# A change to a kernel

A Trainium2 kernel in Tile for eight cores. Each change is traced through the code before it is run; then its result is given, and at the end why.

## The inputs

From the reference program:

~~~python
D_MODEL = 2048
BATCH = 1
SEQ = 256
DEPTH = 1
D_MIX = D_MODEL
CONV_CH = D_MIX // 4
CONV_WIDTH = 31
MLSTM_HEADS = 4
MLSTM_DH = D_MIX // 8
MLSTM_CH = MLSTM_HEADS * MLSTM_DH
QK_CONV_WIDTH = 4
MLSTM_CHUNK = 128
GM_GROUPS = 4
GM_CH = D_MIX // 4
GM_GROUP_CH = GM_CH // GM_GROUPS
GM_CHUNK = 128
D_FF = 4 * D_MODEL
EPS = 1e-6
IN_SIZES = (CONV_CH, CONV_CH,
            MLSTM_CH, MLSTM_CH, MLSTM_CH, MLSTM_CH,
            MLSTM_HEADS, MLSTM_HEADS,
            GM_CH, GM_CH)
N_IN = sum(IN_SIZES)
IN_SPLITS = tuple(int(s) for s in np.cumsum(IN_SIZES)[:-1])
kernel_name = "hybrid_conv_mlstm_gmlp_trunk"
_first_inputs = setup_float32
_narrow_inputs = setup_float32
~~~

The reference program's inputs, by name, type and shape, before any split over the cores:

~~~text
x: bfloat16 [1, 256, 2048]
ln_mix_g: bfloat16 [1, 2048]
w_in: bfloat16 [1, 2048, 6152]
conv_w: bfloat16 [1, 31, 512]
conv_b: bfloat16 [1, 512]
conv_norm_g: bfloat16 [1, 512]
conv_norm_b: bfloat16 [1, 512]
qk_conv_w: bfloat16 [1, 4, 2048]
qk_conv_b: bfloat16 [1, 2048]
igate_b: bfloat16 [1, 4]
fgate_b: bfloat16 [1, 4]
mlstm_norm_g: bfloat16 [1, 1024]
gm_norm_g: bfloat16 [1, 512]
gm_norm_b: bfloat16 [1, 512]
gm_w: bfloat16 [1, 4, 128, 128]
gm_b: bfloat16 [1, 4, 128]
w_out: bfloat16 [1, 2048, 2048]
ln_mlp_g: bfloat16 [1, 2048]
w_up: bfloat16 [1, 2048, 8192]
w_down: bfloat16 [1, 8192, 2048]
final_g: bfloat16 [2048]
~~~

## The kernel

This version passes the check below. Parts that the changes do not touch are left out, as marked.

~~~python
import numpy as np
import ml_dtypes
from concourse import mybir, bass
from concourse.engine_type import EngineType
from concourse.libnrt import ArmIdentity
from concourse.replica_groups import get_dma_mask_from_physical
BF = mybir.dt.bfloat16
F32 = mybir.dt.float32
A = mybir.AluOpType
ACTF = mybir.ActivationFunctionType
A3 = ("core_a", "core_b", "hbm")
A2 = ("core_a", "core_b")
H2 = ("core_b", "hbm")
G8 = [list(range(8))]
EPS = 1e-6
def input_shard_spec():
    return {
        "x": (None, None, "core_a"),
        "ln_mix_g": (None, "core_a"),
        "w_in": (None, "core_a", None),
        "conv_w": (None, None, A3),
        "conv_b": (None, A3),
        "conv_norm_g": (None, A3),
        "conv_norm_b": (None, A3),
        "igate_b": (None, H2),
        "fgate_b": (None, H2),
        "mlstm_norm_g": (None, H2),
        "gm_norm_g": (None, A3),
        "gm_norm_b": (None, A3),
        "gm_w": (None, A2, None, None),
        "gm_b": (None, A2, None),
        "w_out": (None, None, A3),
        "ln_mlp_g": (None, A3),
        "w_up": (None, None, A3),
        "w_down": (None, A3, None),
    }
_CORES = {}
def _core(logical):
    if not _CORES:
        for k in range(128):
            a = ArmIdentity(k, n=128)
            _CORES[a.logical] = a.pa
    return _CORES[logical]
def _tables():
    p = np.arange(128)
    ident = np.eye(128, dtype=np.float32)
    triu = (p[:, None] <= p[None, :]).astype(np.float32)
    e64 = (p[:, None] % 64 == np.arange(64)[None, :]).astype(np.float32)
    blk = (p[:, None] % 16 == p[None, :] % 16).astype(np.float32)
    gsel = (p[:, None] == p[None, :] // 16).astype(np.float32)
    taps = np.zeros((128, 32), np.float32)
    for i in range(16):
        if i:
            taps[2 * i - 1, i] = 0.5
        taps[2 * i, 16 + i] = 0.5
    sel_g = np.zeros((128, 32), np.float32)
    sel_c = np.zeros((128, 132), np.float32)
    for q in range(128):
        ty, c = q // 16 % 4, q % 16
        if ty >= 2:
            sel_g[q, (ty - 2) * 16 + c] = 1.0
        else:
            sel_c[q, 3 + ty * 64 + 4 * c] = 1.0
    flags = np.zeros((8, 146), np.float32)
    for r in range(8):
        flags[r, r // 4] = 1.0
        for s in range(8):
            if s % 4 == r % 4:
                flags[r, 2 + s] = 1.0
                gm = flags[r, 18:146].reshape(2, 2, 4, 8)
                gm[:, :, r % 4, s] = 1.0
    flags[:, 10:18] = flags[:, 2:10]
    tb = np.concatenate([ident, e64, triu * 0.5, gsel, blk, taps, sel_g, sel_c], axis=1).astype(ml_dtypes.bfloat16)
    return tb, flags
def kernel(tc, ins, outs):
    nc = tc.nc
    out = outs[0]
    tb_np, fl_np = _tables()
    tb_d = nc.inline_tensor(tb_np, name="tab_bf")
    fl_d = nc.inline_tensor(fl_np, name="tab_flags")
    ET = mybir.EngineType
    with tc.sbuf_pool(name="sb", bufs=1) as sb, tc.psum_pool(name="pp", bufs=8) as pp:
        def S(shape, dt, name):
            return sb.tile(shape, dt, name=name)
        def PS():
            return pp.tile([128, 512], F32, name="ps")
        V, ACT, PE, POOL, SP = nc.vector, nc.scalar, nc.tensor, nc.gpsimd, nc.sync
        ss_r = S([128, 8, 2], F32, "ss_r")
# ... lines 89 to 94 left out
        st_r = S([128, 8, 24], F32, "st_r")
        ac_r = S([128, 8, 256], BF, "ac_r")
        hb_r = [S([128, 8, 128], BF, f"hb_r{b}") for b in range(2)]
        xg_r = [S([128, 8, 128], BF, f"xg_r{t}") for t in range(2)] + [S([128, 8, 256], BF, "xg_r2")]
        xo_r = [S([128, 256], BF, f"xo_r{t}") for t in range(2)]
        cuts = [[(0, 4)], [(0, 1), (1, 2), (2, 3), (3, 3.5), (3.5, 3.75), (3.75, 4)]]
        dz_r = [[S([128, int((b - a) * 512)], BF, f"dz_r{t}_{i}") for i, (a, b) in enumerate(cuts[t])] for t in range(2)]
        fo_r = [[S([128, 2, 256], BF, f"fo_r{t}_{h}") for h in range(4)] for t in range(2)]
        shared = [ss_r, gz_r, q_r, k_r, v_r, o_r, st_r, ac_r] + hb_r + cx_r + xg_r + xo_r + sum(dz_r + fo_r, [])
        with tc.collective(replica_groups=G8, shared_outs=[t[:] for t in shared], sems=28) as cc, \
                tc.manual_schedule(engines={ET.PE, ET.Activation, ET.DVE, ET.SP, ET.Pool}):
            sem_i = [0]
            def pair(*xs):
                sems = [cc.sems[sem_i[0] + n] for n in range(len(xs))]
                sem_i[0] += len(xs)
                for arm in tc.SwitchCoreId([EngineType.Pool], n=128):
                    me = arm.logical
                    peer = _core(me - me % 8 + ((me % 8) ^ 4))
                    for sem, (dst, src) in zip(sems, xs):
                        cc.remote_dma(dst, src, remote_sem=sem, pid=peer.pnc, routing_id=peer.rid,
                                      dma_engine_mask=get_dma_mask_from_physical(arm.pa.phys, peer.phys))
                for sem, (dst, src) in zip(sems, xs):
                    cc.wait_inc(sem, 8, acquire=[dst])
            open_sem = {}
            def bcast(dst, src, group=None, last=True, **kw):
                if group not in open_sem:
                    open_sem[group] = [cc.sems[sem_i[0]], 0, []]
                    sem_i[0] += 1
                g = open_sem[group]
                g[1] += cc.remote_dma_broadcast_einops(dst, src, remote_sem=g[0], **kw)
                g[2].append(dst)
                if last:
                    cc.wait_inc(g[0], g[1], acquire=g[2])
                    del open_sem[group]
            AG = "R p f -> S p R f"
            SYNC = mybir.DependencyInfo(mybir.DependencyClass.Sync, mybir.DependencyReason.DATA)
            flight = []
            def wload(dst, src, after=None, depth=4):
                i = SP.dma_start(out=dst, in_=src)
                if len(flight) >= depth:
                    tc.add_manual_dep(i.ins, flight[-depth].ins.name, SYNC, reason="bounded prefetch")
                if after is not None:
                    tc.add_manual_dep(i.ins, after.ins.name, SYNC, reason="prefetch behind an exchange")
                flight.append(i)
            tb = S([128, 772], BF, "tb")
            lrow = S([8, 128], BF, "lrow")
            xt = S([128, 2, 1024], BF, "xt")
            ACT.dma_start(out=tb[:, 0:128], in_=tb_d[:, 0:128])
            SP.dma_start(out=xt[:, 0, :], in_=ins["x"][0][0:128, :])
            ACT.dma_start(out=xt[:, 1, :], in_=ins["x"][0][128:256, :])
            ACT.dma_start(out=lrow[:], in_=ins["ln_mix_g"][0].rearrange("(a p) -> a p", p=128))
            ACT.preload_act_table_set("natural_log_exp_and_others")
            ident = tb[:, 0:128]
            e64 = tb[:, 128:192]
            trih = tb[:, 192:320]
            gsel = tb[0:8, 320:448]
            blk_b = tb[:, 448:576]
            taps = tb[0:31, 576:608]
            sel_g = tb[:, 608:640]
            sel_c = tb[:, 640:772]
            w_in = ins["w_in"][0]
            wgt = S([128, 8, 8], BF, "wgt")
            wx = S([128, 8, 512], BF, "wx")
            wq = S([128, 8, 256], BF, "wq")
            wk = S([128, 8, 256], BF, "wk")
            wv = S([128, 8, 256], BF, "wv")
            wo = S([128, 8, 256], BF, "wo")
            pid = nc.sync.partition_id()
            head = (pid & 3).with_bounds(max_val=3)
            def pieces(dst, off, n):
                src = w_in[:, bass.ds(off, n)].rearrange("(j p) c -> p j c", p=128)
                if n == 256:
                    return [(dst[:, b * 4:b * 4 + 4, :], src[:, b * 4:b * 4 + 4, :]) for b in range(2)]
                return [(dst, src)]
            fl = S([128, 146], F32, "fl")
            qkr = S([5, 2, 256], BF, "qkr")
            cwr = S([31, 64], BF, "cwr")
            gb = S([128, 2], BF, "gb")
            brow = S([1, 64], BF, "brow")
            gmw = S([128, 128], BF, "gmw")
            prow = S([3, 128], BF, "prow")
            lnp = S([128, 4, 64], BF, "lnp")
            mg = S([128, 256], BF, "mg")
            small = [
                (gb[:, 0:1], ins["igate_b"][0:1, :].broadcast_to([128, 1])),
                (gb[:, 1:2], ins["fgate_b"][0:1, :].broadcast_to([128, 1])),
                (brow[:], ins["conv_b"][0:1, :]),
                (gmw[:], ins["gm_w"][0, 0]),
                (prow[0:1, :], ins["gm_b"][0]),
            ] + [(lnp[:, q, :], ins[n][0:1, :].broadcast_to([128, 64]))
                 for q, n in ((2, "gm_norm_g"), (3, "gm_norm_b"), (0, "conv_norm_g"), (1, "conv_norm_b"))] + [
                (mg[:], ins["mlstm_norm_g"][0:1, :].broadcast_to([128, 256])),
                (prow[1:3, :], ins["ln_mlp_g"][0].rearrange("(a p) -> a p", p=128)),
            ]
            big = (pieces(wk[:], 2048 + head * 256, 256) + pieces(wv[:], 3072 + head * 256, 256)
                   + pieces(wo[:], 4096 + head * 256, 256))
            wxs = w_in[:, bass.ds(((pid & 3) * 512 + ((pid >> 1) & 1) * 4104).with_bounds(max_val=5640), 512)].rearrange("(j p) c -> p j c", p=128)
            for b in range(4):
                wload(wx[:, b * 2:b * 2 + 2, :], wxs[:, b * 2:b * 2 + 2, :])
            SP.dma_start(out=tb[:, 128:772], in_=tb_d[:, 128:772])
            SP.dma_start(out=fl[:], in_=fl_d[bass.ds(pid, 1), :].broadcast_to([128, 146]))
            for d_, s_ in [
                (qkr[0:4], ins["qk_conv_w"][0].rearrange("t (s f) -> t s f", s=2)[:, :, bass.ds(head * 256, 256)]),
                (qkr[4:5],
                 ins["qk_conv_b"].rearrange("o (s f) -> o s f", s=2)[:, :, bass.ds(head * 256, 256)]),
                (cwr[:], ins["conv_w"][0]),
            ]:
                SP.dma_start(out=d_, in_=s_)
            SP.dma_start(out=wgt[:], in_=w_in[:, 5120:5128].rearrange("(j p) c -> p j c", p=128))
            for p_ in pieces(wq[:], 1024 + head * 256, 256):
                wload(*p_)
            for n, p_ in enumerate(big):
                for d_, s_ in small[n * 2:n * 2 + 2]:
                    SP.dma_start(out=d_, in_=s_)
                wload(*p_)
            for d_, s_ in small[len(big) * 2:]:
                SP.dma_start(out=d_, in_=s_)
            wup = [S([128, 8, 1024], BF, f"wup{m}") for m in range(2)]
            wu = ins["w_up"][0].rearrange("(e m p) f -> m p e f", m=2, p=128)
            def load_up(grp, m, after=None, bs=range(4)):
                for b in bs:
                    wload(wup[m][:, b * 2:b * 2 + 2, grp * 512:grp * 512 + 512], wu[m][:, b * 2:b * 2 + 2, grp * 512:grp * 512 + 512], after=after)
            wdn = S([128, 8, 2048], BF, "wdn")
            wd = ins["w_down"][0].rearrange("(j p) c -> p j c", p=128)
            def load_down(n):
                for b in range(4):
                    wload(wdn[:, b * 2:b * 2 + 2, n * 512:n * 512 + 512], wd[:, b * 2:b * 2 + 2, n * 512:n * 512 + 512])
            ones_w = S([128, 512], BF, "ones_w")
            V.memset(ones_w[:], 0.0)
            eps_c = S([128, 1], F32, "eps_c")
            V.memset(eps_c[:], EPS)
            ones_f = S([128, 128], F32, "ones_f")
            V.memset(ones_f[:], 1.0)
            ones_b = S([1, 256], BF, "ones_b")
            V.memset(ones_b[:], 1.0)
            one_col = S([128, 1], BF, "one_col")
            V.memset(one_col[:], 1.0)
            eps4 = S([128, 4], F32, "eps4")
            V.memset(eps4[:, 0:2], EPS)
# ... lines 234 to 239 left out
            POOL.memset(none_c[:], -1.0)
            sel = S([128, 240], BF, "sel")
            POOL.memset(sel[:], 0.0)
            zero_r = S([128, 256], F32, "zero_r")
            POOL.memset(zero_r[:], 0.0)
            abuf = S([128, 288], BF, "abuf")
            POOL.memset(abuf[:, 0:32], 0.0)
            POOL.memset(abuf[:, 287:288], 0.0)
            q_s = S([128, 2, 260], BF, "q_s")
            rhB = S([128, 260], F32, "rhB")
            kz = S([128, 2, 260], BF, "kz")
            POOL.memset(q_s[:, :, 0:4], 0.0)
            POOL.memset(rhB[:, 0:4], 0.0)
            POOL.memset(kz[:, :, 0:4], 0.0)
            tf = S([128, 384], F32, "tf")
            ident_f, triu_f, blk_f = tf[:, 0:128], tf[:, 128:256], tf[:, 256:384]
            POOL.tensor_copy(out=ident_f, in_=ident)
            POOL.tensor_scalar(out=triu_f, in0=trih, scalar1=2.0, scalar2=None, op0=A.mult)
            POOL.tensor_copy(out=blk_f, in_=blk_b)
            hg = (nc.gpsimd.partition_id() >> 2).with_bounds(max_val=1)
            hv = (nc.vector.partition_id() >> 2).with_bounds(max_val=1)
            hq = (hv * 128).with_bounds(max_val=128)
            def warm(n):
                pw_ = PS()
                for _ in range(n):
                    PE.matmul(pw_[:], lhsT=ones_w[:, 0:128], rhs=ones_w[:], start=True, stop=True)
            warm(5)
            ssp = S([128, 2], F32, "ssp")
            junk = S([128, 1024], BF, "junk")
            lng = S([128, 8], F32, "lng")
            xT = S([128, 8, 256], BF, "xT")
            parts = [(0, 0, 4), (0, 4, 8), (1, 0, 4), (1, 4, 8)]
            pts = []
            for t, k0, k1 in parts:
                if len(pts) == 2:
                    pl = PS()[:].bitcast(BF)
                    PE.transpose(pl[:, 0:8], lrow[:], ident[0:8, 0:8])
                    V.tensor_copy(out=lng[:], in_=pl[:, 0:8])
                pt = PS()[:].bitcast(BF).rearrange("p (k f) -> p k f", k=8)
                pts.append(pt)
                for k in range(k0, k1):
                    PE.transpose(pt[:, k, :], xt[:, t, k * 128:k * 128 + 128], ident)
            for (t, k0, k1), pt in zip(parts, pts):
                if (t, k0) == (0, 4):
                    for k in range(4, 8):
                        ACT.activation(out=xT[:, k, 0:128], in_=pt[:, k, :], func=ACTF.Copy, scale=lng[:, k:k + 1])
                else:
                    V.tensor_tensor(out=xT[:, k0:k1, t * 128:t * 128 + 128], in0=pt[:, k0:k1, :], in1=lng[:, k0:k1].unsqueeze(2).broadcast_to([128, k1 - k0, 128]), op=A.mult)
            ACT.activation(out=junk[:], in_=xt[:, 0, :], func=ACTF.Square, accum_out=ssp[:, 0:1])
            ACT.activation(out=junk[:], in_=xt[:, 1, :], func=ACTF.Square, accum_out=ssp[:, 1:2])
            bcast(ss_r[:], ssp[:], repeat=AG)
            mk = S([128, 256], F32, "mk")
            mk_t = S([128, 128], F32, "mk_t")
# ... lines 293 to 297 left out
            def chan(w, m, p):
                for k in range(8):
                    PE.matmul(p[:, 0:256], lhsT=w[:, k, m * 128:m * 128 + 128], rhs=xT[:, k, :], start=(k == 0), stop=(k == 7))
            def tok(w, t, p):
                for k in range(8):
                    PE.matmul(p[:, 0:256], lhsT=xT[:, k, t * 128:t * 128 + 128], rhs=w[:, k, :], start=(k == 0), stop=(k == 7))
            def qkconv(z, n, N):
                p = PS()
                for m in range(2):
                    for j in range(4):
                        PE.matmul(p[:, m * N:m * N + N], lhsT=qkd[:, (n * 2 + m) * 4 + j, :], rhs=z[:, m, 1 + j:1 + j + N], start=(j == 0), stop=(j == 3))
                return p
# ... lines 310 to 313 left out
            def conv_in(t, b, k):
                PE.matmul(px[b][:, t * 128:t * 128 + 128], lhsT=wxv[:, k, b], rhs=xT[:, k, t * 128:t * 128 + 128], start=(t == 0 and k == 0), stop=(t == 1 and k == 7))
            for t, k2 in ((0, 0), (0, 1), (1, 0), (0, 2), (1, 1), (0, 3)):
                for b in range(4):
                    for k in range(k2 * 2, k2 * 2 + 2):
                        conv_in(t, b, k)
            for b in range(4):
                for k in range(4, 8):
                    conv_in(1, b, k)
                if b % 2:
                    ACT.copy(out=xs[:, b, :], in_=px[b][:, 0:256])
                    bcast(cx_r[b // 2][:].rearrange("p b n -> p (b n)"), xs[:, b - 1:b + 1, :].rearrange("p b n -> p (b n)"), rearrange="R (S t) n -> S (R t) n", group="cx", last=b == 3)
                else:
                    V.tensor_copy(out=xs[:, b, :], in_=px[b][:, 0:256])
            sst = S([128, 2], F32, "sst")
# ... lines 329 to 349 left out
            for t in range(2):
                V.tensor_scalar(out=gz[:, t, :], in0=pGt[:, t * 8:t * 8 + 8], scalar1=rh[:, t:t + 1], scalar2=None, op0=A.mult)
            bcast(gz_r[:], gz[:].rearrange("p t c -> p (t c)"), repeat=AG)
            pc = S([128, 32], BF, "pc")
            pc32 = S([128, 4, 5], F32, "pc32")
# ... lines 355 to 361 left out
            def diag(n):
                V.tensor_tensor(out=qkd[:, n * 4:n * 4 + 4, :], in0=ident.unsqueeze(1).broadcast_to([128, 4, 128]),
                                in1=pc32[:, n, 0:4].unsqueeze(2).broadcast_to([128, 4, 128]), op=A.mult)
            def adiag(n):
                for c in range(n * 4, n * 4 + 4):
                    ACT.activation(out=qkd[:, c, :], in_=ident, func=ACTF.Copy, scale=pc32[:, n, c % 4:c % 4 + 1])
            diag(0)
            diag(1)
            pq_ = [PS(), PS()]
            chan(wq, 0, pq_[0])
            chan(wq, 1, pq_[1])
            pr = PS()
            for t in range(2):
                PE.matmul(pr[:, t * 128:t * 128 + 128], lhsT=ones_f[:].bitcast(mybir.dt.float32r), rhs=dgr[:, t, :].bitcast(mybir.dt.float32r), start=True, stop=True)
            ACT.copy(out=q_s[:, 0, 4:260], in_=pq_[0][:, 0:256])
            adiag(2)
            ACT.copy(out=q_s[:, 1, 4:260], in_=pq_[1][:, 0:256])
            ACT.copy(out=rhB[:, 4:260], in_=pr[:, 0:256])
            gbf = S([128, 2], F32, "gbf")
            V.tensor_copy(out=gbf[:], in_=gb[:])
# ... lines 382 to 417 left out
            pB = PS()
            PE.matmul(pB[:, 0:2], lhsT=triu_f, rhs=lf[:], start=True, stop=False)
            PE.matmul(pB[:, 1:2], lhsT=ones_f[:], rhs=lf[:, 0:1], start=False, stop=True)
            zz = S([128, 2, 128], F32, "zz")
            for t in range(2):
# ... lines 423 to 425 left out
            V.scalar_tensor_tensor(out=x2[:], in0=x2[:], scalar=1.0 / 0.044715, in1=zz[:], op0=A.add, op1=A.mult)
            ACT.copy(out=k_s[:, 0, :], in_=pk_[0][:, 0:256])
            ks = ACT.copy(out=k_s[:, 1, :], in_=pk_[1][:, 0:256])
            ACT.activation(out=x2[:], in_=x2[:], func=ACTF.Tanh, scale=0.044715 * 0.7978845608028654)
            pair((k_r[:], k_s[:]))
            w_out = ins["w_out"][0]
            wo_ac = S([128, 8, 256], BF, "wo_ac")
            wo_hb = S([128, 8, 256], BF, "wo_hb")
            wload(wo_ac[0:64], w_out[0:512, :].rearrange("(r p) c -> p r c", p=64), after=ks)
            wload(wo_ac[64:128], w_out[1536:2048, :].rearrange("(r p) c -> p r c", p=64))
            x_own = S([128, 2, 256], BF, "x_own")
            SP.dma_start(out=x_own[:], in_=ins["x"][0][:, bass.ds(head * 256, 256)].rearrange("(t p) c -> p t c", p=128))
            for b in range(2):
                wload(wo_hb[:, b * 4:b * 4 + 4, :], w_out[512 + b * 512:1024 + b * 512, :].rearrange("(j p) c -> p j c", p=128))
            fgr = S([8, 256], BF, "fgr")
            SP.dma_start(out=fgr[:], in_=ins["final_g"].rearrange("(g c) -> g c", g=8))
            adiag(3)
            mgh = S([128, 256], BF, "mgh")
# ... lines 444 to 454 left out
            qsel = S([128, 2, 132], BF, "qsel")
            V.tensor_tensor(out=qsum[:], in0=q_s[:, :, bass.ds(hq, 132)], in1=q_r[:, :, bass.ds(hq, 132)], op=A.add)
            V.tensor_tensor(out=qsel[:], in0=qsum[:], in1=rhB[:, bass.ds(hq, 132)].unsqueeze(1).broadcast_to([128, 2, 132]), op=A.mult)
            u = S([128, 2], F32, "u")
            V.tensor_tensor(out=u[:], in0=li[:], in1=pB[:, 0:2], op=A.subtract)
# ... lines 460 to 465 left out
            for t in range(2):
                for n in range(16):
                    PE.matmul(pV[:, t * 64:t * 64 + 64], lhsT=abuf[:, t * 128 + 1 + 2 * n:t * 128 + 1 + 2 * n + 128],
                              rhs=cvd[:, n, :], start=(n == 0), stop=False)
                PE.matmul(pV[:, t * 64:t * 64 + 64], lhsT=ones_b[0:1, 0:128], rhs=brow[:], start=False, stop=True)
            pq = qkconv(qsel, 0, 128)
            pg = PS()[:].bitcast(BF)
# ... lines 473 to 478 left out
            for t in range(2):
                bs = V.bn_stats(out=st[:, t * 6:t * 6 + 6], in_=pV[:, t * 64:t * 64 + 64])
            load_up(0, 0, after=bs)
            bcast(st_r[:], st[:], repeat=AG)
            V.tensor_tensor(out=kz[:, :, 4:260], in0=ksum[:], in1=rhB[:, 4:260].unsqueeze(1).broadcast_to([128, 2, 256]), op=A.mult)
            pU = PS()
# ... lines 485 to 487 left out
            def silu_in(p, n, N, name, zb):
                th = S([128, 2, N], BF, name + "th")
                for m in range(2):
                    c = n * 2 + m
                    ACT.activation(out=th[:, m, :], in_=p[:, m * N:m * N + N], func=ACTF.Tanh, scale=0.5, bias=bhalf[:, c:c + 1])
                    ACT.activation(out=zb[:, m, :], in_=p[:, m * N:m * N + N], func=ACTF.Identity, bias=pc32[:, c, 4:5])
                return th, zb
# ... lines 495 to 516 left out
            for t in range(2):
                V.scalar_tensor_tensor(out=Parg[:, t, :], in0=Mb[:, bass.ds(hq, 128)], scalar=u[:, t:t + 1], in1=mk[:, t * 128:t * 128 + 128], op0=A.subtract, op1=A.max)
            Pm = S([128, 2, 128], F32, "Pm")
            ACT.activation(out=Pm[:], in_=Parg[:], func=ACTF.Exp, scale=-1.0)
            kT = S([128, 2, 256], BF, "kT")
            V.scalar_tensor_tensor(out=kT[:, 0, :], in0=kth[:, 0, :], scalar=1.0, in1=kzb[:, 0, :], op0=A.add, op1=A.mult)
            mcol = S([128, 1], F32, "mcol")
            V.scalar_tensor_tensor(out=mk_t[:], in0=Mb[:, bass.ds(hq, 128)], scalar=1.0, in1=ident_f, op0=A.mult, op1=A.mult, accum_out=mcol[:])
            V.scalar_tensor_tensor(out=kT[:, 1, :], in0=kth[:, 1, :], scalar=1.0, in1=kzb[:, 1, :], op0=A.add, op1=A.mult)
            nmr = S([128, 4], F32, "nmr")
# ... lines 527 to 547 left out
            at_ = V.scalar_tensor_tensor(out=At[:].rearrange("p t n -> p (t n)"), in0=pS[:, 0:256], scalar=1.0 / 64, in1=Pm[:].rearrange("p t n -> p (t n)"), op0=A.mult, op1=A.mult)
            load_up(0, 1, after=at_, bs=(0, 1))
            POOL.tensor_tensor(out=gn[:], in0=gn[:], in1=lnp[:, 2:3, :].broadcast_to([128, 2, 64]), op=A.mult)
            V.scalar_tensor_tensor(out=mcol[:], in0=pB[:, bass.ds(hv, 1)], scalar=mcol[:], in1=m40[:], op0=A.add, op1=A.max)
            flo = S([128, 1], F32, "flo")
            ACT.activation(out=flo[:], in_=mcol[:], func=ACTF.Exp, scale=-1.0)
# ... lines 554 to 562 left out
            for n, vv in enumerate((v_s, v_r)):
                for t in range(2):
                    PE.matmul(pN[:, 0:256], lhsT=At[:, t, :], rhs=vv[:, t, :], start=(n == 0 and t == 0), stop=(n == 1 and t == 1))
            pSp = PS()
            PE.matmul(pSp[:, 0:128], lhsT=gwT[:], rhs=gnb[:].rearrange("p t n -> p (t n)"), start=True, stop=True)
# ... lines 568 to 578 left out
            pX1 = PS()
            pX = [[PS()[:, 0:128] for t in range(2)], [pX1[:, t * 128:t * 128 + 128] for t in range(2)]]
            for m in range(2):
                for t in range(2):
                    PE.matmul(pX[m][t], lhsT=x_own[:, t, m * 128:m * 128 + 128], rhs=ident, start=(m == 0 or t == 0), stop=False)
            osum = S([128, 256], F32, "osum")
            POOL.tensor_tensor(out=osum[:], in0=o_s[:, bass.ds(hg, 1), :].rearrange("p a c -> p (a c)"), in1=o_r[:, bass.ds(hg, 1), :].rearrange("p a c -> p (a c)"), op=A.add)
            pA = PS()[:].bitcast(BF)
            for t in range(2):
# ... lines 588 to 590 left out
            POOL.tensor_tensor(out=fac[:], in0=d2[:], in1=nhalf[:, 0:1], op=A.pow)
            bcast(ac_r[:], acT[:], repeat=AG)
            warm(4)
            tho = S([128, 256], F32, "tho")
            ACT.activation(out=tho[:], in_=osum[:], func=ACTF.Tanh, scale=0.5)
            V.scalar_tensor_tensor(out=tho[:], in0=tho[:], scalar=1.0, in1=mgh[:], op0=A.add, op1=A.mult)
            hb = S([128, 256], BF, "hb")
            for b in range(2):
                V.scalar_tensor_tensor(out=hb[:, b * 128:b * 128 + 128], in0=pN[:, b * 128:b * 128 + 128], scalar=fac[:], in1=tho[:, b * 128:b * 128 + 128], op0=A.mult, op1=A.mult)
            POOL.tensor_copy(out=sel[:, 112:128], in_=blk_b[:, 0:16])
            pH = PS()[:].bitcast(BF)
            hbT = S([128, 256], BF, "hbT")
            def ac_part(m, t):
                for r in range(8):
                    i = PE.matmul(pX[m][t], lhsT=wo_ac[:, r, m * 128:m * 128 + 128], rhs=ac_r[:, r, t * 128:t * 128 + 128], start=False, stop=False)
                    first = i if r == 0 else first
                return first
            def hb_part(m, t, b):
                for i in range(4):
                    PE.matmul(pX[m][t], lhsT=wo_hb[:, i * 2 + b, m * 128:m * 128 + 128], rhs=hb_r[b][:, t * 4 + i, :], start=False, stop=(b == 1 and i == 3 and (m == 0 or t == 1)))
            for b in range(2):
                PE.transpose(pH[:, b * 128:b * 128 + 128], hb[:, b * 128:b * 128 + 128], ident)
                V.tensor_copy(out=hbT[:, b * 128:b * 128 + 128], in_=pH[:, b * 128:b * 128 + 128])
                bcast(hb_r[b][:], hbT[:, b * 128:b * 128 + 128], repeat=AG)
            pf = PS()
            PE.matmul(pf[:, 0:256], lhsT=gsel, rhs=fgr[:], start=True, stop=True)
            fg = S([128, 256], BF, "fg")
            V.tensor_copy(out=fg[:], in_=pf[:, 0:256])
            x1T = S([128, 2, 256], BF, "x1T")
            x1g = S([128, 2, 256], BF, "x1g")
            mm = ac_part(0, 0)
            load_up(0, 1, after=mm, bs=(2, 3))
            ac_part(0, 1)
            hb_part(0, 0, 0)
            hb_part(0, 1, 0)
            for t in range(2):
                hb_part(0, t, 1)
                ACT.activation(out=x1g[:, 0, t * 128:t * 128 + 128], in_=pX[0][t], func=ACTF.Copy, scale=lnm[:, 1:2])
                bcast(xg_r[t][:], x1g[:, 0, t * 128:t * 128 + 128], repeat=AG)
            for t in range(2):
                ac_part(1, t)
                hb_part(1, t, 0)
                hb_part(1, t, 1)
            last = ACT.activation(out=x1g[:, 1, :], in_=pX1[:, 0:256], func=ACTF.Copy, scale=lnm[:, 2:3])
            bcast(xg_r[2][:], x1g[:, 1, :], repeat=AG)
            for t in range(2):
                V.tensor_copy(out=x1T[:, 0, t * 128:t * 128 + 128], in_=pX[0][t])
            V.tensor_copy(out=x1T[:, 1, :], in_=pX1[:, 0:256])
            def rowsum(src, name):
                sq = S([128, 1], F32, "sq" + name)
                ACT.activation(out=junk[:, 0:256], in_=src, func=ACTF.Square, accum_out=sq[:])
                return sq
            def rowfac(sq, name, p):
                pqs = PS()
                PE.matmul(pqs[:, 0:1], lhsT=blk_f.bitcast(mybir.dt.float32r), rhs=sq[:].bitcast(mybir.dt.float32r), start=True, stop=True)
                v = S([128, 1], F32, "v" + name)
                V.tensor_scalar(out=v[:], in0=pqs[:, 0:1], scalar1=1.0 / 2048, scalar2=EPS, op0=A.mult, op1=A.add)
                r = S([128, 1], F32, "r" + name)
                POOL.tensor_tensor(out=r[:], in0=v[:], in1=p, op=A.pow)
                return r
            load_up(1, 0, after=last)
            load_up(1, 1)
            for n in range(4):
# ... lines 654 to 656 left out
            sqa = []
            for grp in range(2):
                pU4 = [PS() for _ in range(4)]
                for m in range(2):
                    if grp == 0 and m == 1:
                        pT = PS()[:].bitcast(BF).rearrange("p (t c) -> p t c", t=4)
                        for t in range(2):
# ... lines 664 to 667 left out
                        for t in range(2):
                            bcast(xo_r[t][:], x1k[:, t, :], rearrange="R (S t) c -> S (R t) c", group="xo", last=t == 1)
                    if grp == 1 and m == 1:
                        r2.append(rowfac(sqa[0], "a0", none_c[:]))
                    def up(f, t, N):
                        ff = grp * 4 + f
                        for e in range(8):
                            rhs = xg_r[t // 128][:, e, :] if N == 128 else xg_r[2][:, e, :]
                            PE.matmul(pU4[f][:, t:t + N], lhsT=wup[m][:, e, ff * 128:ff * 128 + 128], rhs=rhs,
                                      start=(m == 0 and e == 0 and t == 0), stop=(m == 1 and e == 7))
                    if m == 0:
                        for t in range(2):
                            for f in range(4):
                                up(f, t * 128, 128)
                    else:
                        for f in range(4):
                            up(f, 0, 256)
                for f in range(4):
                    rl = S([128, 256], BF, f"rl{f}")
                    ACT.activation(out=rl[:], in_=pU4[f][:, 0:256], func=ACTF.Relu)
                    V.tensor_tensor(out=hm[:, grp * 4 + f, :], in0=rl[:], in1=rl[:], op=A.mult)
                sqa.append(rowsum(xo_r[grp][:], f"a{grp}"))
            ACT.preload_act_table_set("natural_log_exp_and_others")
            dzs = [wq[:].rearrange("p g c -> p (g c)"), wk[:].rearrange("p g c -> p (g c)")]
            fin = [S([128, 256], BF, f"fin{t}") for t in range(2)]
            pz = [None, None]
            def down(t, a, b, mid=None):
                c0, c1 = int(a * 512), int(b * 512)
                pd = PS()
                for j in range(8):
                    if j == 4 and mid:
                        mid()
                    PE.matmul(pd[:, 0:c1 - c0], lhsT=hm[:, j, t * 128:t * 128 + 128], rhs=wdn[:, j, c0:c1], start=(j == 0), stop=(j == 7))
                dst = dzs[t][:, c0:c1]
                if (c0 // 256) % 4 in (2, 6) or a == 3.5:
                    ACT.copy(out=dst, in_=pd[:, 0:c1 - c0])
                else:
                    V.tensor_copy(out=dst, in_=pd[:, 0:c1 - c0])
                for i, (p, q) in enumerate(cuts[t]):
                    if q == b:
                        if t:
                            bcast(dz_r[t][i][:], dzs[t][:, int(p * 512):c1], rearrange="R (S t) c -> S (R t) c", group="dz" if i < 3 else f"dz{i}", last=i >= 2)
                        else:
                            bcast(dz_r[t][i][:].rearrange("p (r c) -> p r c", r=8), wq[:], rearrange="R (S t) g c -> S (g t) R c")
            pzh = []
            def reduce(g, h):
                if not pzh:
                    pzh.extend([PS(), PS()])
                for i, (a, b) in enumerate(cuts[1]):
                    o = int(g * 256 + h * 128 - a * 512)
                    if 0 <= o < (b - a) * 512:
                        PE.matmul(pzh[h][:, 0:128], lhsT=sel[:, 112 - g * 16:240 - g * 16], rhs=dz_r[1][i][:, o:o + 128], start=(g == 0), stop=(g == 7))
            def resid():
                zsum = S([128, 256], F32, "zsum")
                V.tensor_reduce(out=zsum[:], in_=dz_r[0][0][:].rearrange("p (r c) -> p c r", r=8), axis=mybir.AxisListType.X, op=A.add)
                x2f = S([128, 256], F32, "x2f")
                V.scalar_tensor_tensor(out=x2f[:], in0=zsum[:], scalar=r2[0][:], in1=xo_r[0][:], op0=A.mult, op1=A.add)
                return x2f, rowsum(x2f[:], "b0")
            def rowrs(t, sqs):
                pqs = PS()
                for n, sq in enumerate(sqs):
                    PE.matmul(pqs[:, 0:1], lhsT=blk_f.bitcast(mybir.dt.float32r), rhs=sq[:].bitcast(mybir.dt.float32r), start=(n == 0), stop=(n == len(sqs) - 1))
                rs = S([128, 1], F32, f"rs{t}")
                ACT.activation(out=rs[:], in_=pqs[:, 0:1], func=ACTF.Ln, scale=1.0 / 2048, bias=eps_c[:])
                ACT.activation(out=rs[:], in_=rs[:], func=ACTF.Exp, scale=-0.5)
                return rs
            def finish0(x2f, sq):
                rs = rowrs(0, [sq])
                V.scalar_tensor_tensor(out=fin[0][:], in0=x2f[:], scalar=rs[:], in1=fg[:], op0=A.mult, op1=A.mult)
            def finish1():
                sqs = []
                x2h = [S([128, 128], F32, f"x2h{h}") for h in range(2)]
                cs = [slice(h * 128, h * 128 + 128) for h in range(2)]
                for h in range(2):
                    reduce(6, h)
                    reduce(7, h)
                    sqs.append(S([128, 1], F32, f"sqb1{h}"))
                    V.scalar_tensor_tensor(out=x2h[h][:], in0=pzh[h][:, 0:128], scalar=r2[1][:], in1=xo_r[1][:, cs[h]], op0=A.mult, op1=A.add)
                    if h:
                        V.scalar_tensor_tensor(out=zero_r[:, cs[h]], in0=x2h[h][:], scalar=1.0, in1=x2h[h][:], op0=A.mult, op1=A.mult, accum_out=sqs[h][:])
                    else:
                        ACT.activation(out=junk[:, 0:128], in_=x2h[h][:], func=ACTF.Square, accum_out=sqs[h][:])
                for h in range(2):
                    V.tensor_tensor(out=x2h[h][:], in0=x2h[h][:], in1=fg[:, cs[h]], op=A.mult)
                rs = rowrs(1, sqs)
                ACT.activation(out=fin[1][:, cs[0]], in_=x2h[0][:], func=ACTF.Copy, scale=rs[:])
                V.tensor_scalar(out=fin[1][:, cs[1]], in0=x2h[1][:], scalar1=rs[:], scalar2=None, op0=A.mult)
            def send(t, i):
                bcast(fo_r[t][i][:], fin[t][i * 32:i * 32 + 32, :].rearrange_multi_partition("(g t) c -> g t c", g=2), repeat="R g t c -> S (R t) g c")
                eng_q.append((ACT if t and i % 2 == 0 else SP, out[0][t * 128:t * 128 + 128, i * 512:i * 512 + 512], fo_r[t][i][:].rearrange("p g c -> p (g c)")))
            eng_q = []
            down(0, 0, 1)
            down(0, 1, 2)
            r2.append(rowfac(sqa[1], "a1", none_c[:]))
            for n in range(2, 4):
                down(0, n, n + 1)
            down(1, 0, 1)
            down(1, 1, 2)
            x2a = resid()
            down(1, 2, 3)
            down(1, 3, 3.5, mid=lambda: finish0(*x2a))
            send(0, 0)
            down(1, 3.5, 3.75)
            down(1, 3.75, 4)
            for i in range(1, 4):
                send(0, i)
            for h in range(2):
# ... lines 775 to 777 left out
            for i in range(4):
                send(1, i)
            for eng, o, i in eng_q:
                eng.dma_start(out=o, in_=i)
~~~

## The check

Each version is built for the chip and then run in the instruction-level simulator with its race detector on. The run must end, and the outputs must be finite and agree with the reference within bounds. A version can fail by a data race, a semaphore race, a deadlock, NaN or inf, wrong values, a read of memory that it has not written, or a refusal by the build. The simulator fills memory that was never written with NaN and refuses most reads of bytes that still belong to an earlier tile. Tile gives a tile its slot at its first write; tiles of one tag take their slots in the order in which the code first writes them, while other ready work may be reordered; a deadlock over slots is found when the kernel is built. The race detector takes semaphore waits and drains, with what follows from them, as order. Queue order serves between TensorE's matmuls and transposes, except in the row-tile case below; on another engine it does not order a compute instruction's write after an earlier compute instruction's read, whatever the distance. It also counts as data races, when nothing orders them, two engines on one PSUM bank and 32-partition quadrant, reads included; two matmuls from different row tiles of one tiling mode into one bank and quadrant; and two Pool instructions in which different Q7 cores both read or both write the same 16 partitions, the cores being counted from each operand's start partition. A wait on an engine's compute instruction covers its earlier compute instructions. Most reads of SBUF or PSUM bytes last written under another tensor's name are refused, padding included.

## Change 1, to the kernel above

~~~diff
--- before.py
+++ after.py
@@ -10,27 +10,27 @@
 ACTF = mybir.ActivationFunctionType
 A3 = ("core_a", "core_b", "hbm")
 A2 = ("core_a", "core_b")
-H2 = ("core_b", "hbm")
+O3 = ("hbm", "core_a", "core_b")
 G8 = [list(range(8))]
 EPS = 1e-6
 def input_shard_spec():
     return {
-        "x": (None, None, "core_a"),
-        "ln_mix_g": (None, "core_a"),
-        "w_in": (None, "core_a", None),
+        "x": (None, None, "hbm"),
+        "ln_mix_g": (None, "hbm"),
+        "w_in": (None, "hbm", None),
         "conv_w": (None, None, A3),
         "conv_b": (None, A3),
         "conv_norm_g": (None, A3),
         "conv_norm_b": (None, A3),
-        "igate_b": (None, H2),
-        "fgate_b": (None, H2),
-        "mlstm_norm_g": (None, H2),
+        "igate_b": (None, A2),
+        "fgate_b": (None, A2),
+        "mlstm_norm_g": (None, A2),
         "gm_norm_g": (None, A3),
         "gm_norm_b": (None, A3),
         "gm_w": (None, A2, None, None),
         "gm_b": (None, A2, None),
-        "w_out": (None, None, A3),
-        "ln_mlp_g": (None, A3),
+        "w_out": (None, None, O3),
+        "ln_mlp_g": (None, O3),
         "w_up": (None, None, A3),
         "w_down": (None, A3, None),
     }
@@ -47,7 +47,7 @@
     triu = (p[:, None] <= p[None, :]).astype(np.float32)
     e64 = (p[:, None] % 64 == np.arange(64)[None, :]).astype(np.float32)
     blk = (p[:, None] % 16 == p[None, :] % 16).astype(np.float32)
-    gsel = (p[:, None] == p[None, :] // 16).astype(np.float32)
+    gsel = (p[:, None] == p[None, :] // 32 + p[None, :] // 16 % 2 * 4).astype(np.float32)
     taps = np.zeros((128, 32), np.float32)
     for i in range(16):
         if i:
@@ -56,19 +56,19 @@
     sel_g = np.zeros((128, 32), np.float32)
     sel_c = np.zeros((128, 132), np.float32)
     for q in range(128):
-        ty, c = q // 16 % 4, q % 16
+        ty, c = q // 32, q % 16
         if ty >= 2:
             sel_g[q, (ty - 2) * 16 + c] = 1.0
         else:
             sel_c[q, 3 + ty * 64 + 4 * c] = 1.0
     flags = np.zeros((8, 146), np.float32)
     for r in range(8):
-        flags[r, r // 4] = 1.0
+        flags[r, r % 2] = 1.0
         for s in range(8):
-            if s % 4 == r % 4:
+            if s // 2 == r // 2:
                 flags[r, 2 + s] = 1.0
                 gm = flags[r, 18:146].reshape(2, 2, 4, 8)
-                gm[:, :, r % 4, s] = 1.0
+                gm[:, :, r // 2, s] = 1.0
     flags[:, 10:18] = flags[:, 2:10]
     tb = np.concatenate([ident, e64, triu * 0.5, gsel, blk, taps, sel_g, sel_c], axis=1).astype(ml_dtypes.bfloat16)
     return tb, flags
@@ -109,7 +109,7 @@
                 sem_i[0] += len(xs)
                 for arm in tc.SwitchCoreId([EngineType.Pool], n=128):
                     me = arm.logical
-                    peer = _core(me - me % 8 + ((me % 8) ^ 4))
+                    peer = _core(me - me % 8 + ((me % 8) ^ 1))
                     for sem, (dst, src) in zip(sems, xs):
                         cc.remote_dma(dst, src, remote_sem=sem, pid=peer.pnc, routing_id=peer.rid,
                                       dma_engine_mask=get_dma_mask_from_physical(arm.pa.phys, peer.phys))
@@ -160,7 +160,7 @@
             wv = S([128, 8, 256], BF, "wv")
             wo = S([128, 8, 256], BF, "wo")
             pid = nc.sync.partition_id()
-            head = (pid & 3).with_bounds(max_val=3)
+            head = (pid >> 1).with_bounds(max_val=3)
             def pieces(dst, off, n):
                 src = w_in[:, bass.ds(off, n)].rearrange("(j p) c -> p j c", p=128)
                 if n == 256:
@@ -188,7 +188,7 @@
             ]
             big = (pieces(wk[:], 2048 + head * 256, 256) + pieces(wv[:], 3072 + head * 256, 256)
                    + pieces(wo[:], 4096 + head * 256, 256))
-            wxs = w_in[:, bass.ds(((pid & 3) * 512 + ((pid >> 1) & 1) * 4104).with_bounds(max_val=5640), 512)].rearrange("(j p) c -> p j c", p=128)
+            wxs = w_in[:, bass.ds(((pid >> 1) * 512 + ((pid >> 2) & 1) * 4104).with_bounds(max_val=5640), 512)].rearrange("(j p) c -> p j c", p=128)
             for b in range(4):
                 wload(wx[:, b * 2:b * 2 + 2, :], wxs[:, b * 2:b * 2 + 2, :])
             SP.dma_start(out=tb[:, 128:772], in_=tb_d[:, 128:772])
@@ -210,10 +210,10 @@
             for d_, s_ in small[len(big) * 2:]:
                 SP.dma_start(out=d_, in_=s_)
             wup = [S([128, 8, 1024], BF, f"wup{m}") for m in range(2)]
-            wu = ins["w_up"][0].rearrange("(e m p) f -> m p e f", m=2, p=128)
+            wu = ins["w_up"][0].rearrange("(h q m p) f -> m p q h f", h=2, m=2, p=128)
             def load_up(grp, m, after=None, bs=range(4)):
                 for b in bs:
-                    wload(wup[m][:, b * 2:b * 2 + 2, grp * 512:grp * 512 + 512], wu[m][:, b * 2:b * 2 + 2, grp * 512:grp * 512 + 512], after=after)
+                    wload(wup[m][:, b * 2:b * 2 + 2, grp * 512:grp * 512 + 512], wu[m][:, b, :, grp * 512:grp * 512 + 512], after=after)
             wdn = S([128, 8, 2048], BF, "wdn")
             wd = ins["w_down"][0].rearrange("(j p) c -> p j c", p=128)
             def load_down(n):
@@ -256,8 +256,8 @@
             POOL.tensor_copy(out=ident_f, in_=ident)
             POOL.tensor_scalar(out=triu_f, in0=trih, scalar1=2.0, scalar2=None, op0=A.mult)
             POOL.tensor_copy(out=blk_f, in_=blk_b)
-            hg = (nc.gpsimd.partition_id() >> 2).with_bounds(max_val=1)
-            hv = (nc.vector.partition_id() >> 2).with_bounds(max_val=1)
+            hg = (nc.gpsimd.partition_id() & 1).with_bounds(max_val=1)
+            hv = (nc.vector.partition_id() & 1).with_bounds(max_val=1)
             hq = (hv * 128).with_bounds(max_val=128)
             def warm(n):
                 pw_ = PS()
@@ -607,7 +607,7 @@
                 return first
             def hb_part(m, t, b):
                 for i in range(4):
-                    PE.matmul(pX[m][t], lhsT=wo_hb[:, i * 2 + b, m * 128:m * 128 + 128], rhs=hb_r[b][:, t * 4 + i, :], start=False, stop=(b == 1 and i == 3 and (m == 0 or t == 1)))
+                    PE.matmul(pX[m][t], lhsT=wo_hb[:, i * 2 + b, m * 128:m * 128 + 128], rhs=hb_r[b][:, i * 2 + t, :], start=False, stop=(b == 1 and i == 3 and (m == 0 or t == 1)))
             for b in range(2):
                 PE.transpose(pH[:, b * 128:b * 128 + 128], hb[:, b * 128:b * 128 + 128], ident)
                 V.tensor_copy(out=hbT[:, b * 128:b * 128 + 128], in_=pH[:, b * 128:b * 128 + 128])
@@ -698,11 +698,14 @@
                     if j == 4 and mid:
                         mid()
                     PE.matmul(pd[:, 0:c1 - c0], lhsT=hm[:, j, t * 128:t * 128 + 128], rhs=wdn[:, j, c0:c1], start=(j == 0), stop=(j == 7))
-                dst = dzs[t][:, c0:c1]
+                dst, src = dzs[t][:, c0:c1], pd[:, 0:c1 - c0]
+                if t == 0:
+                    g0 = c0 // 256 % 4 * 2 + c0 // 1024
+                    dst, src = wq[:, g0:g0 + 3:2, :], src.rearrange("p (g c) -> p g c", g=2)
                 if (c0 // 256) % 4 in (2, 6) or a == 3.5:
-                    ACT.copy(out=dst, in_=pd[:, 0:c1 - c0])
+                    ACT.copy(out=dst, in_=src)
                 else:
-                    V.tensor_copy(out=dst, in_=pd[:, 0:c1 - c0])
+                    V.tensor_copy(out=dst, in_=src)
                 for i, (p, q) in enumerate(cuts[t]):
                     if q == b:
                         if t:
@@ -711,12 +714,13 @@
                             bcast(dz_r[t][i][:].rearrange("p (r c) -> p r c", r=8), wq[:], rearrange="R (S t) g c -> S (g t) R c")
             pzh = []
             def reduce(g, h):
+                slot = g % 4 * 2 + g // 4
                 if not pzh:
                     pzh.extend([PS(), PS()])
                 for i, (a, b) in enumerate(cuts[1]):
                     o = int(g * 256 + h * 128 - a * 512)
                     if 0 <= o < (b - a) * 512:
-                        PE.matmul(pzh[h][:, 0:128], lhsT=sel[:, 112 - g * 16:240 - g * 16], rhs=dz_r[1][i][:, o:o + 128], start=(g == 0), stop=(g == 7))
+                        PE.matmul(pzh[h][:, 0:128], lhsT=sel[:, 112 - slot * 16:240 - slot * 16], rhs=dz_r[1][i][:, o:o + 128], start=(g == 0), stop=(g == 7))
             def resid():
                 zsum = S([128, 256], F32, "zsum")
                 V.tensor_reduce(out=zsum[:], in_=dz_r[0][0][:].rearrange("p (r c) -> p c r", r=8), axis=mybir.AxisListType.X, op=A.add)
@@ -754,7 +758,7 @@
                 V.tensor_scalar(out=fin[1][:, cs[1]], in0=x2h[1][:], scalar1=rs[:], scalar2=None, op0=A.mult)
             def send(t, i):
                 bcast(fo_r[t][i][:], fin[t][i * 32:i * 32 + 32, :].rearrange_multi_partition("(g t) c -> g t c", g=2), repeat="R g t c -> S (R t) g c")
-                eng_q.append((ACT if t and i % 2 == 0 else SP, out[0][t * 128:t * 128 + 128, i * 512:i * 512 + 512], fo_r[t][i][:].rearrange("p g c -> p (g c)")))
+                eng_q.append((ACT if t and i % 2 == 0 else SP, out[0][t * 128:t * 128 + 128, :].rearrange("p (h q c) -> p q h c", h=2, q=4)[:, i], fo_r[t][i][:]))
             eng_q = []
             down(0, 0, 1)
             down(0, 1, 2)
~~~

### Trace

1. The diff in order.
 - Specs: `x`, `ln_mix_g`, `w_in` are cut by `hbm`. The gate biases and `mlstm_norm_g` go from `H2` to `A2`. `w_out`, `ln_mlp_g` go from `A3` to `O3 = ("hbm","core_a","core_b")`.
 - Tables: `gsel`, `ty`, `flags`.
 - `pair`: peer `^ 4` becomes `^ 1`.
 - `head`, `wxs`: SP indices built on `pid >> 1`.
 - `wu`, `load_up`: row order of `w_up`.
 - `hg`, `hv`: `& 1`.
 - `hb_part`: slot of `hb_r`.
 - `down`: for t=0, a strided write into `wq`.
 - `reduce`: `slot` offset into `sel`.
 - `send`: column view of `out`.
 - No tile, tag, pool or semaphore is added.

2. Numbering of the cores. In the old code `x` is cut by `core_a`, and the own columns are `head * 256` with `head = pid & 3`; `w_out` is cut by `A3`. For these to name the same 256 columns, pid = 4a + 2b + h, so `hbm` is bit 0. The new `pid >> 1` is 2a + b, the `A2` index, and matches `igate_b`, `fgate_b`, `mlstm_norm_g`. The bound 3 holds because `fl_d[bass.ds(pid, 1), :]` already needs pid in 0..7.

3. Which columns does a core own? `O3` gives j(r) = 4(r&1) + (r>>1). `x_own` reads local `head * 256` of an `x` that holds half h, so global 1024h + 256(r>>1) = 256 j(r). For r=0, 1, 3, 7, j is 0, 4, 5, 7. `x_own`, `w_out` and `ln_mlp_g` agree.

4. `wxs`. pid 0,1 give 0; pid 2,3 give 512; pid 4,5 give 1024+4104 = 5128; pid 6,7 give 5640. These are the two conv blocks and the two GM blocks (4096+1024+8 = 5128), each held by both K halves. The maximum 5640 equals the bound, and 5640+512 = 6152 is the width of `w_in`.

5. Selection of the exchanged channels. `"R (S t) n -> S (R t) n"` puts sender R on partitions 16R..16R+15. The type of R is now R>>1, so partition q has type q//32: q=16 (R=1) type 0, q=64 (R=4) type 2, q=127 type 3. The new `ty` says this. Both K halves hit the same column of `sel_c` or `sel_g` and are added. The destination's channels follow S in `A3` order, unchanged, and `gm_w` under `A2` is group S>>1 as before.

6. `flags`. `flags[r, r % 2]` is the token half, which `hg` and `hv` also take as pid & 1. The mask `s // 2 == r // 2` marks s=r and s=r^1, one sender per K half; r=5 marks 4 and 5. `gm[:, :, r // 2, s]` indexes head r//2, below 4. The lines that consume `fl` are left out, but layout and meaning of each column are kept.

7. `pair`. Does the peer hold the same head and the other K half? For me=6, peer 7: head 3, halves 0 and 1. Exchanged `k_r` and `k_s` are therefore partials of one head, and `osum` and `qsum` add the right pair. The wait stays `cc.wait_inc(sem, 8, acquire=[dst])`. The engine mask comes from `get_dma_mask_from_physical` with a nearer peer; whether the increment total depends on the mask is not shown, and the Trainium skill does not say how this call counts. No printed line shows a different total, so this stays a residual risk.

8. `hb_part`. Sender R holds head R>>1 and token half R&1, so head i, half t sits at R = 2i + t. i=0,t=1 reads 1; i=3,t=1 reads 7. `wo_hb[:, i * 2 + b]` still holds rows of head i, block b. `ac_part` contracts by `A3` channel and needs no change.

9. `w_up`. `xg_r` slot e is sender R = 2q + h with columns 1024h + 256q + 128m + p. The view `"(h q m p) f -> m p q h f"` has q = 2048/(2·2·128) = 4, and `wu[m][:, b, :, ...]` fills e = 2b, 2b+1 with q=b, h=0,1. Shapes [128, 2, 512] on both sides. b=3 fills e=6,7, that is j=3 and 7, matching step 3.

10. `down` at t=0. All calls have width 512. Group G must land in slot 2(G%4) + G//4. c0=0: g0=0, slots 0,2 for G=0,1. c0=512: g0=4, slots 4,6. c0=1024: g0=1, slots 1,3. c0=1536: g0=5, slice 5:8:2, slots 5,7 for G=6,7. Eight slots are filled once each before the broadcast at b=4 reads `wq`. Source and destination are [128, 2, 256]. Do the VectorE and ScalarE writes clash? VectorE takes c0=0 and 1024, ScalarE 512 and 1536: slots 0..3 against 4..7, disjoint. PSUM reads at unit step are legal for both engines. Old weight reads of `wq` are tracked on the same tile.

11. `"R (S t) g c -> S (g t) R c"` puts slot g on partitions 16g, the partition of owner g in `xo_r[0]`. `resid` thus adds matching columns. `gsel` picks `fgr` row p//32 + 4(p//16%2) = j(p//16): p=16 gives 4, p=127 gives 7, inside the eight rows of `tb[0:8]`.

12. `reduce`. `sel[:, 112:128]` holds the 16-column selector, so output partition is 16·slot + t. g=0 has slot 0 (112:240), g=4 slot 1 (96:224), g=7 slot 7 (0:128). `start=(g == 0)` still writes all 128 partitions, other rows as zeros, and later g add. The calls for early g are in the lines left out at 775 to 777; their index remains g, so the order of start and stop is untouched.

13. `send`. Rows 32i..32i+31 of `fin` are slots 2i and 2i+1, columns j = i and i+4. The view `"p (h q c) -> p q h c"` at `[:, i]` gives columns 1024h + 256i, shape [128, 2, 256], equal to `fo_r[t][i][:]` with g = h. i=3 ends at 2048. The four stores interleave by column and do not overlap, so ACT and SP need no order between them.

14. Weighing. Every permutation was composed to its consumer and agrees; no wait was removed and every new operand is in bounds. The riskiest new access is the strided write `wq[:, g0:g0 + 3:2, :]` feeding one broadcast; g0 = 0, 4, 1, 5 closes it. The unseen increment count of the nearer pair is the remaining doubt. The forecast is a pass.

Verdict before the run: it passes the check (chance of passing: 84 in 100).

### Result

The version failed with a semaphore race.

~~~text
concourse.bass_interp.WorkerRaceCondition: Worker process crashed during simulation: 1 (exit code 1), 3 (exit code 1), 4 (exit code 1), 5 (exit code 1), 6 (exit code 1), 7 (exit code 1), 8 (exit code 1)
Worker 1 raised bass_rust.SemaphoreRace: DVE (I-813) waits for semaphore $104 collective_3_88 >= 8, which can be met part-way through core 1 (I-460) (incremented it to 16): on hardware the wait may pass before all of it has landed.
(The other workers' errors are in this exception's `raised`, and on stderr.)
~~~

## Trying a fix

Step 7 named this doubt: DVE's I-813 waits for collective_3_88 >= 8, the count in `cc.wait_inc(sem, 8, acquire=[dst])`, while I-460 of core 1, the new `^ 1` peer, raises it to 16. The wait must announce 16; this line serves every pair, and `bcast` takes returned counts.

~~~diff
--- before.py
+++ after.py
@@ -115,5 +115,5 @@
                                       dma_engine_mask=get_dma_mask_from_physical(arm.pa.phys, peer.phys))
                 for sem, (dst, src) in zip(sems, xs):
-                    cc.wait_inc(sem, 8, acquire=[dst])
+                    cc.wait_inc(sem, 16, acquire=[dst])
             open_sem = {}
             def bcast(dst, src, group=None, last=True, **kw):
~~~

With 16 announced, a reader of an exchanged buffer passes only after the whole remote copy has landed, and each semaphore serves one copy. The new risk is a pair whose engine mask yields fewer increments, which would end in a deadlock; all four pairs differ only in bit 0, so equal totals are expected. A wrong value hidden behind the race is less likely, since the permutations agree. Chance of passing: 88 in 100.

The patched version was refused by the build.

~~~text
[INTERNAL_ERROR] [NCC_INLA001] Unhandled exception with message: === BIR verification failed ===
Reason: Instruction output is consumed by FP32r matmult I-432 but is not rounded to FP32r
Instruction: I-370
Opcode: Activation
Instruction Source: (Activation: I-370)Source Kernel "test_kernel:timed_kernel"File "kernel.py",line 337
~~~

### A second try, on top of the first

The run shows no semaphore race any more; the build now refuses, whether or not the race hid it. Matmul I-432 reads its operand as FP32r, while Activation I-370, `kernel.py` line 337, writes that operand without rounding to FP32r. Line 337 is left out. The only printed early matmul of that kind is the one into `pr`, with `dgr[:, t, :].bitcast(mybir.dt.float32r)`, so I-370 likely writes `dgr`. No line of change 1 touches this. A repair must round at the producer or read plain float32; the producer is not printed, so the reader is mended, as `pB` already multiplies `triu_f` and `lf` in float32. The same slip stands in `rowfac` and `rowrs`, where `sq` is an F32 accumulator output and `blk_f` an F32 copy.

~~~diff
--- before.py
+++ after.py
@@ -373,5 +373,5 @@
             pr = PS()
             for t in range(2):
-                PE.matmul(pr[:, t * 128:t * 128 + 128], lhsT=ones_f[:].bitcast(mybir.dt.float32r), rhs=dgr[:, t, :].bitcast(mybir.dt.float32r), start=True, stop=True)
+                PE.matmul(pr[:, t * 128:t * 128 + 128], lhsT=ones_f[:], rhs=dgr[:, t, :], start=True, stop=True)
             ACT.copy(out=q_s[:, 0, 4:260], in_=pq_[0][:, 0:256])
             adiag(2)
@@ -643,5 +643,5 @@
             def rowfac(sq, name, p):
                 pqs = PS()
-                PE.matmul(pqs[:, 0:1], lhsT=blk_f.bitcast(mybir.dt.float32r), rhs=sq[:].bitcast(mybir.dt.float32r), start=True, stop=True)
+                PE.matmul(pqs[:, 0:1], lhsT=blk_f, rhs=sq[:], start=True, stop=True)
                 v = S([128, 1], F32, "v" + name)
                 V.tensor_scalar(out=v[:], in0=pqs[:, 0:1], scalar1=1.0 / 2048, scalar2=EPS, op0=A.mult, op1=A.add)
@@ -731,5 +731,5 @@
                 pqs = PS()
                 for n, sq in enumerate(sqs):
-                    PE.matmul(pqs[:, 0:1], lhsT=blk_f.bitcast(mybir.dt.float32r), rhs=sq[:].bitcast(mybir.dt.float32r), start=(n == 0), stop=(n == len(sqs) - 1))
+                    PE.matmul(pqs[:, 0:1], lhsT=blk_f, rhs=sq[:], start=(n == 0), stop=(n == len(sqs) - 1))
                 rs = S([128, 1], F32, f"rs{t}")
                 ACT.activation(out=rs[:], in_=pqs[:, 0:1], func=ACTF.Ln, scale=1.0 / 2048, bias=eps_c[:])
~~~

No printed matmul reads FP32r after the patch, so the rounding rule has nothing to test there. Operands, shapes and accumulation flags stay, and float32 products are no less exact. The risks are an FP32r matmul in a left-out line, which would be refused in the same way, and the fact that the version before change 1 passed with these casts, so the trigger is not fully explained. Both lower the chance. Chance of passing: 66 in 100.

The patched version passed the check.

The run confirms that 16 and the three float32 readers together pass; the patched version was not run on a chip. The new count cures the race. The second patch guessed at left-out line 337. Which cast mattered was not tested, nor why the kernel before change 1 passed with all three. The message named one matmul, so that "The same slip stands in `rowfac` and `rowrs`" is not shown. Nor did the refusal by the build show that the semaphore race was gone; only the last run shows that. It gives up FP32r at those sites. "The wait must announce 16" holds only while the mask is kept.

## Why change 1 failed

The deciding rule is in the message and in the Trainium skill's DMA page: each participating engine posts its own +1 after its own data, and an intermediate value does not tell which bytes have landed. Before the change, 8 was the full total for the `^ 4` peer, and that protected the same line. That the mask for the `^ 1` peer names 16 engines is inferred from the two totals, as the body of `get_dma_mask_from_physical` is not printed.

The build's rule for the second refusal is in its own message: an Activation's output that an FP32r matmul reads must be rounded to FP32r. Reading plain float32 removes that demand. The version before change 1 passed with the same printed casts, so what brought the refusal out stays open.

On a chip (not run) a reader could see stale bytes of `dst`: the message says the wait may pass early on hardware, and the DMA page measured stale data below the full count.

The trace in hindsight. Step 7 went wrong. It saw that the mask comes "with a nearer peer" and asked whether the total depends on it, then closed with "No printed line shows a different total, so this stays a residual risk." It kept the 8 without deriving it, as though the mask did not set it.

The printed code argued against that. The Trainium skill gives 16 as the usual DMA total and one increment per participating engine; an 8 beside an explicit `dma_engine_mask` therefore suggests a mask of eight engines, and the diff changes the peer behind the mask's second argument while leaving the constant. The doubt deserved to lead the verdict. Step 14 instead named the strided `wq` write as the riskiest access and ranked the count as a leftover.

The FP32r refusal could not be foreseen from the diff, which changes none of the three printed matmuls with that cast. The layout arithmetic in steps 2 to 6 and 8 to 13 agrees with the pass of the patched version, which keeps all of it.

To carry over. When a change gives a masked remote DMA a different peer, recompute its semaphore total from the engines in the new mask and compare it with the count in `wait_inc`; a count below the total lets a reader start on part of the data.
